# A change to a kernel

A Trainium2 kernel in raw Bass. Each change is traced through the code before it is run; then its result is given, and at the end why.

## The inputs

From the reference program:

~~~python
D_MODEL = 1024
BATCH = 1
SEQ = 256
DEPTH = 1
MEM_LEN = 256
HEAD_DIM = 64
LRU_WIDTH = D_MODEL // 2
LRU_BLOCKS = 8
LRU_BLOCK_W = LRU_WIDTH // LRU_BLOCKS
CONV_W = 4
LRU_C = 8.0
MOBA_HEADS = 4
MOBA_WIDTH = MOBA_HEADS * HEAD_DIM
MOBA_BLOCK = 256
MOBA_TOPK = 3
Q_CHUNK = 128
MEM_HEADS = 4
MEM_WIDTH = MEM_HEADS * HEAD_DIM
MIX_WIDTH = LRU_WIDTH + MOBA_WIDTH + MEM_WIDTH
IN_WIDTH = 2 * LRU_WIDTH + 3 * MOBA_WIDTH + MEM_WIDTH
D_FF = ((8 * D_MODEL // 3 + 127) // 128) * 128
NORM_EPS = 1e-6
DEPTH_2 = 2
CHUNK = 64
Q_BLOCK = 128
EPS = 1e-6
MAX_OFFSET = 4096
HG_HEADS = 4
HG_DK = 128
HG_DV = 128
HG_WIDTH = HG_HEADS * HG_DV
MLA_HEADS = 8
MLA_NOPE = 64
MLA_ROPE = 32
MLA_V = 64
MLA_Q_LORA = 384
MLA_KV_LORA = 256
MLA_DQK = MLA_NOPE + MLA_ROPE
MLA_WIDTH = MLA_HEADS * MLA_V
ROPE_BASE = 10000.0
N_EXPERTS = 16
N_GROUPS = 4
EXPERTS_PER_GROUP = N_EXPERTS // N_GROUPS
TOPK_GROUPS = 1
TOP_K = 2
D_EXPERT = 512
IN_COLS = int(sum(IN_SIZES))
_drawn_inputs = setup_inputs
def setup_inputs(seed=0):
    out = dict(first_inputs(seed))
    for name, value in second_inputs(seed + 1).items():
        if name != "x":
            out[name + "_2"] = value
    return out
def setup_inputs(seed=0):
    import zlib
    import numpy as np
    out = dict(_drawn_inputs(seed))
    spreads = {}
    factors = {'ffn1_norm': 3.167,
     'mix_norm': 4.784,
     'mem_norm': 8.0,
     'lru_a_b': 27.211,
     'lru_x_b': 21.348,
     'moba_q_norm': 6.528,
     'moba_k_norm': 4.124,
     'mem_q_norm': 5.165,
     'mem_k_norm': 8.0,
     'ffn2_norm': 3.191,
     'norm1_g_2': 4.068,
     'hg_lb_logits_2': 4.631,
     'hg_norm_g_2': 29.069,
     'q_norm_g_2': 21.704,
     'kv_norm_g_2': 19.268,
     'final_g_2': 8.724,
     'lru_conv_b': 3.359,
     'norm2_g_2': 8.0,
     'router_bias_2': 8.0}
    for name, (base, spread) in spreads.items():
        noise = np.random.default_rng([zlib.crc32(name.encode()), seed]).standard_normal(out[name].shape)
        drawn = base * np.exp(spread * noise) if base else spread * noise
        out[name] = __import__('jax').numpy.asarray(drawn.astype(out[name].dtype))
    for name, factor in factors.items():
        out[name] = (out[name] * factor).astype(out[name].dtype)
    return out
~~~

## The kernel

This version passes the check below. Parts that the changes do not touch are left out, as marked.

~~~python
from contextlib import ExitStack
import numpy as np
import concourse.bass as bass
from concourse import mybir
F32 = mybir.dt.float32
F32R = mybir.dt.float32r
I32 = mybir.dt.int32
U8 = mybir.dt.uint8
ALU = mybir.AluOpType
ACT = mybir.ActivationFunctionType
AX = mybir.AxisListType
P = 128
SEQ = 256
T = SEQ // P
D = 1024
# ... lines 16 to 25 left out
MH = 8
DQK = NOPE + ROPE
NE, NG, EPG, DE = 16, 4, 4, 512
# ... lines 29 to 43 left out
HALF, QUART = P // 2, P // 4
WIDE = (3, 6, 9, 12)
NARROW = tuple(p for p in range(1, NE) if p not in WIDE)
# ... lines 47 to 55 left out
def build(nc, a):
    ctx = ExitStack()
    with ctx:
        def sb(name, shape, dt=F32):
            return ctx.enter_context(nc.sbuf_tensor("sb_" + name, shape, dt))
        def sem(name):
            return ctx.enter_context(nc.semaphore(name))
        bank = [ctx.enter_context(nc.psum_tensor(f"bank{i}", [P, 512], F32)) for i in range(8)]
# ... lines 64 to 66 left out
        xn = sb("xn", [P, T, D])
# ... lines 68 to 72 left out
        gbc = sb("gbc", [P, D])
        ident = sb("ident", [P, P])
        ones = sb("ones", [P, P])
# ... lines 76 to 90 left out
        rope_t = sb("rope_t", [P, 12, T, 16])
        pos_i = sb("pos_i", [P, T], I32)
        ranks = sb("ranks", [P, 3, NE])
        rank = ranks[:, 0, :]
        router = sb("router", [P, KC, 32])
        rbias = sb("rbias", [P, NE])
        fits = sb("fits", [P, 8], I32)
        by_slot = sb("by_slot", [P, 8])
        w_slot = by_slot[:, 0:1]
# ... lines 100 to 105 stand in the diff
            n = int(np.prod(shape))
            assert at + n <= ARENA, (at, shape)
            v = arena[:, at:at + n]
# ... lines 109 to 188 left out
        diag = view(19008, KC, P)
# ... lines 190 to 217 left out
        put = rounded("put", 18432, SEQ)
        ye_half = view(16384, 512)
        ye_quarter = view(16384, SEQ)
# ... lines 221 to 224 left out
        rt = dist[:, :, :].rearrange("p t (a b) -> p (t a) b", b=T * NE)
        slot_no = view(24064, T * NE)
        before = view(24096, P)
# ... lines 228 to 236 left out
        def slots_of(e):
            return P if e in WIDE else QUART if e in QUARTER else HALF
        def input_of(e):
            if e == 0:
# ... lines 241 to 246 stand in the diff
        def param(tile, name, ap, n):
            at = sum(v[2] for v in rows.values() if v[0] == tile)
            rows[name] = (tile, at, n)
# ... lines 250 to 340 left out
        tiles_used = sem("tiles_used")
# ... lines 342 to 347 left out
            if kind in (512, 1024):
                return w.rearrange("p (k n) -> p k n", n=kind)
            return w[:, 0:KC * kind].rearrange("p (k n) -> p k n", k=KC)
# ... lines 351 to 360 stand in the diff
            if e == 1 and kind in FIRST[0:4]:
                return 6 + FIRST.index(kind)
            if kind in ("d0", "d1"):
                return 6 * NE - 2 + ("d0", "d1").index(kind) if e == NE - 1 else 10 + 6 * (e - 1) + ORDER.index(kind)
            return 10 + 6 * (e - 2) + ORDER.index(kind)
        def wide_tile(kind, e):
            return 6 * WIDE.index(e) + FIRST.index(kind)
# ... lines 368 to 387 left out
        def _(sp):
# ... lines 389 to 392 left out
            def load(pos, src, i=0, step=RING):
                if not (isinstance(i, int) and pos < RING):
                    sp.wait_ge(tiles_used, step * i + (pos - RING + 1))
# ... lines 396 to 405 left out
            for entry in stream:
# ... lines 407 to 410 left out
                if len(entry) == 4:
                    _, gate, up, down = entry
# ... lines 413 to 424 left out
                    def gate_up(p, e, i=0):
                        load(pos + tile_of("g0", p), half(gate, e, 0), i, STEP)
                        load(pos + tile_of("g1", p), half(gate, e, 1), i, STEP)
                        load(pos + tile_of("u1", p), half(up, e, 1), i, STEP)
                    def down_up(p, e, e_before, i=0):
                        load(pos + tile_of("u0", p), half(up, e, 0), i, STEP)
                        load(pos + tile_of("d0", p - 1), down_half(e_before, 0), i, STEP)
                        load(pos + tile_of("d1", p - 1), down_half(e_before, 1), i, STEP)
# ... lines 433 to 450 left out
                _, n, gate, up, down = entry
# ... lines 452 to 488 left out
            sp.dma_start(a["out"][0].rearrange("(t p) d -> p t d", p=P), xn[:, :, :]).then_inc(s["out_stored"], 16)
# ... lines 490 to 493 left out
            def link(ins):
                done[0] += 1
                ins.then_inc(s["pool_chain"], 1)
                pool.wait_ge(s["pool_chain"], done[0])
# ... lines 498 to 578 left out
        def _(act):
            A = act.activation
            def used(name):
                pos = place[name[0]] + name[1] if isinstance(name, tuple) else place[name]
                act.wait_ge(tiles_used, pos + 1)
# ... lines 584 to 594 left out
            def rows(t):
                norms[0] += 1
                act.wait_ge(s["inv"], norms[0])
                c = slice(512, D)
                A(xn[:, t, c], x[:, t, c], ACT.Copy, scale=stat[:, 4, t:t + 1]).then_inc(s["xn_act"], 1)
# ... lines 600 to 623 left out
            def every_token(l):
                pos0 = place[f"moe.{l}"]
                def step(e, i=0):
                    act.wait_ge(tiles_used, RING * i + (pos0 + tile_of("g1", e) + 1))
# ... lines 628 to 654 left out
            def split(name, after=None, halves=(0, 1)):
# ... lines 656 to 658 left out
                for half in halves:
                    c = slice(half * TILE // 2, (half + 1) * TILE // 2)
                    A(mix_hi(name)[:, c], ring[:, pos % RING, c], ACT.Copy).then_inc(s["mix_hi"], 1)
            def ffn_begin(name, halves=(0, 1)):
                pos = place[name]
                act.wait_ge(ring_full[pos % RING], 16 * (pos // RING + 1))
                for half in halves:
                    c = slice(half * TILE // 2, (half + 1) * TILE // 2)
                    A(w_hi[:, 0, c], ring[:, pos % RING, c], ACT.Copy).then_inc(s["w_hi"], 1)
            def ffn(name, n, base, between=None):
                pos0 = place[name]
                def split(i, q):
                    act.wait_ge(ring_full[(pos0 + q) % RING], 16 * i + 16 * ((pos0 + q) // RING + 1))
                    if q >= 2:
                        act.wait_ge(tiles_used, RING * i + (pos0 + q - 1))
                    for half in range(2):
                        c = slice(half * TILE // 2, (half + 1) * TILE // 2)
                        A(w_hi[:, q % 2, c], ring[:, (pos0 + q) % RING, c], ACT.Copy).then_inc(s["w_hi"], 1)
                def silu(i, c):
                    p = c % 2
                    act.wait_ge(tiles_used, RING * i + (pos0 + ffn_pos(n, "gate", c) + 1))
# ... lines 680 to 682 left out
                def hidden(i, c):
                    act.wait_ge(s["product"], 2 * i + (base + c + 1))
                    A(hid_hi[:, c % 2, :], small_a[:, c % 2, :], ACT.Copy).then_inc(s["hid_hi"], 1)
# ... lines 686 to 704 left out
            def sparse(l):
                pos0 = place[f"moe.{l}"]
                def consumed(kind, e, i=0):
                    act.wait_ge(tiles_used, STEP * i + (pos0 + tile_of(kind, e) + 1))
                def hi(kind, e, i=0):
# ... lines 710 to 713 left out
                    else:
                        act.wait_ge(tiles_used, STEP * i + (pos0 + tile_of(FIRST[j % 6 + 3], e) + 1 - STEP))
                    for half in range(2):
                        c = slice(half * TILE // 2, (half + 1) * TILE // 2)
                        A(moe_hi[:, j % 3, c], ring[:, at % RING, c], ACT.Copy).then_inc(s["moe_hi"], 1)
# ... lines 719 to 722 left out
                def window(e, i=0):
                    off = act.value_load(order_i[0:1, 1, bass.ds(TURN * i + e, 1)], min_val=0, max_val=T * SEQ)
                    act.wait_ge(s["w_psum"], TURN * i + (NE * l + e))
                    if e in WIDE:
                        A(pick_own, pick[:, :, bass.ds(off, P)].bitcast(F32), ACT.Copy).then_inc(s["pick_own"], 1)
                        A(xw_parts[0][:, :, :], xg[:, :, bass.ds(off, P)], ACT.Copy)
                        A(xw_wide, xg[:, :, bass.ds(off, P)], ACT.Copy).then_inc(s["wide_in"], 1)
                    else:
                        n = slots_of(e)
                        A(pick_own.rearrange("p t (a s) -> p t a s", s=n),
                          pick[:, :, bass.ds(off, n)].bitcast(F32).unsqueeze(2).broadcast_to([P, T, P // n, n]),
                          ACT.Copy).then_inc(s["pick_own"], 1)
                        A(input_of(e), xg[:, :, bass.ds(off, n)], ACT.Copy).then_inc(s["narrow_in"], 1)
                def silu(e, i=0):
                    n = 4 * slots_of(e)
                    consumed("g1", e, i)
                    if e:
                        act.wait_ge(s["m_prod"], TURN * i + (NE * l + e))
                    A(small_a[:, 0, 0:n], bank[4][:, 0:n], ACT.Silu).then_inc(s["m_silu"], 1)
                def hid_high(e, i=0):
                    act.wait_ge(s["m_hidT"], TURN * i + (NE * l + e + 1))
                    if e in WIDE:
                        A(hidT_hi, bank[4][:, :], ACT.Copy).then_inc(s["m_hid_hi"], 1)
                    else:
                        A(hidT_quarter if e in QUARTER else hidT_half, bank[4][:, 0:4 * slots_of(e)], ACT.Copy).then_inc(s["m_hid_hi"], 1)
                def ye_high(e, i=0):
                    consumed("d1", e, i)
                    if e:
                        act.wait_ge(s["scattered"], TURN * i + (NE * l + e))
                    if e in WIDE:
                        for half in range(2):
                            ins = A(ye_parts[:, 0, half * 512:(half + 1) * 512], bank[6 + half][:, :], ACT.Copy)
                    elif e in QUARTER:
                        ins = A(ye_quarter, bank[6][:, 0:SEQ], ACT.Copy)
                    else:
                        ins = A(ye_half, bank[6][:, :], ACT.Copy)
                    ins.then_inc(s["ye_hi"], 1)
                def pos_copies(b):
                    for n in range(4):
                        act.wait_ge(s["pos_bc"], 8 * l + 4 * b + n + 1)
                        A(pos_bc[:, 8 * b + 2 * n:8 * b + 2 * n + 2, :], two[n], ACT.Copy).then_inc(s["pos_out"], 1)
# ... lines 764 to 772 left out
                def half_behind_wide(e, i=0):
                    hi("d1", e - 1, i)
                    ye_high(e - 1, i)
                    window(e + 1, i)
# ... lines 777 to 784 stand in the diff
                        hi("u0", e + 1, i)
                    hid_high(e, i)
                for k in (0, 2, 4, 6):
# ... lines 788 to 792 left out
                ye_high(0)
# ... lines 794 to 798 left out
                with act.Fori(0, (NE - 4) // TURN) as i:
                    quarter(2, i)
                    wide(3, i)
# ... lines 802 to 808 stand in the diff
                    ins = A(dst[:, r, :], src(r), ACT.Exp, bias=stat[:, 4, r:r + 1], scale=scale,
                            accum_out=stat[:, 5, r:r + 1])
                return ins
# ... lines 812 to 816 left out
            for r, name in enumerate(HEAD_GAINS[0:2]):
# ... lines 818 to 823 left out
            A(xn[:, 0, :], x[:, 0, :], ACT.Square, scale=D ** -0.5, accum_out=stat[:, 0, 0:1]).then_inc(s["sq"], 4)
# ... lines 825 to 848 left out
            A(v2[:, 1], two[2], ACT.Copy).then_inc(s["v_out"], 1)
# ... lines 850 to 866 left out
            A(v2[:, 0], two[2], ACT.Copy).then_inc(s["v_out"], 1)
# ... lines 868 to 902 left out
            A(mixT[:, 6:8, :], PT_BANK[1][0][:, :].rearrange("p (a c) -> p a c", a=2), ACT.Copy).then_inc(s["mix_heads"], 1)
# ... lines 904 to 906 left out
            A(ada_rows, bank[0][:, :], ACT.Copy).then_inc(s["ada_rows"], 1)
# ... lines 908 to 911 left out
            for l in range(LAYERS):
# ... lines 913 to 927 left out
                if l == 0:
                    act.wait_ge(s["ada_turned"], 3)
                    A(ada_rows, bank[3][:, :], ACT.Copy).then_inc(s["ada_rows"], 1)
# ... lines 931 to 1027 left out
                A(oaT_parts[0][:, :, :], oaT[:, :, :], ACT.Copy).then_inc(s["oaT_hi"], 1)
                for name, after in (("br_a1", "br_b1"), ("w_out1", "br_b1"), ("w_out2", "br_a0")):
                    split(f"{name}.{l}", after=f"{after}.{l}")
                for k in range(KC):
                    if k % 2 == 0:
                        act.wait_ge(s["mergedT"], 4 * l + k // 2 + 1)
                    ins = A(mT_parts[0][:, k, :], bank[4 + k // 2][:, (k % 2) * SEQ:(k % 2 + 1) * SEQ], ACT.Copy)
                    if k % 2:
                        ins.then_inc(s["mT_act"], 1)
                split(f"w_out3.{l}", after=f"br_a1.{l}")
# ... lines 1038 to 1044 stand in the diff
                    sparse(l)
                with act.Else():
                    every_token(l)
                    if l < LAYERS - 1:
                        for name, n in SLOT_COUNTS["act"]:
                            act.sem_inc(s[name], n)
            norm()
        @block.tensor
        def _(pe):
            mm, tr = pe.matmul, pe.transpose
# ... lines 1055 to 1061 stand in the diff
                    turns[0] += 1
                order = [(t, k) for t in range(T) for k in ks]
                if turns[0] == 1:
                    order = [(t, k) for k in ks for t in range(T)]
                for t, k in order:
                    pe.wait_ge(s["xn"], T * (turns[0] - 1) + t + 1 + (turns[0] > 1))
                    if k >= KC // 2:
                        pe.wait_ge(s["xn_act"], T * (turns[0] - 1) + t + 1)
                    c = slice(512 * (k // 4) + k % 4, 512 * (k // 4 + 1), 4) if by_row else slice(k * P, (k + 1) * P)
# ... lines 1071 to 1074 left out
            def turn_memory():
                pe.wait_ge(s["xn"], 1)
# ... lines 1077 to 1087 left out
            def by_feature(name, out, x_lo, turned=None):
# ... lines 1089 to 1100 left out
                ins.then_inc(tiles_used, 1)
            def by_token(name, out, x_lo):
# ... lines 1103 to 1109 left out
                ins.then_inc(tiles_used, 1)
            def rows_parts(name, l_parts, out, start, stop, half_done=None, by_quarter=False):
                w = (ring_tile(mix_hi(name).unsqueeze(1), 0, 1024), ring_tile(w_lo, place[name], 1024))
                pe.wait_ge(s["mix_lo"], split_no[name] + 1)
                if by_quarter:
# ... lines 1115 to 1122 left out
                    ins.then_inc(tiles_used, 1)
# ... lines 1124 to 1133 left out
                ins.then_inc(tiles_used, 1)
            def mem_product(name, out):
# ... lines 1136 to 1144 left out
                ins.then_inc(tiles_used, 1)
            def rows_product(pos, lhs, out, start, stop, i=0, by_quarter=False):
# ... lines 1147 to 1155 left out
                ins.then_inc(tiles_used, 1)
            def every_token(l):
                pos0 = place[f"moe.{l}"]
                def rows(kind, e, out, kh, i=0):
                    at = pos0 + tile_of(kind, e)
                    landed(at, i)
                    w = slot_view(at, 512)
                    for j in range(4):
                        for k in range(4):
                            ins = mm(out[j // 2][:, (j % 2) * SEQ:(j % 2 + 1) * SEQ], w[:, k, j * P:(j + 1) * P],
                                     hT[:, 4 * kh + k, :], start=kh == 0 and k == 0 and j % 2 == 0,
                                     stop=kh == 1 and k == 3, skip_group_check=True)
                    ins.then_inc(tiles_used, 1)
                def down(e, i=0, first=False, last=False):
                    pe.wait_ge(s[f"full_dve.{l}"], 2 * i + (2 * e + 4))
                    h = small_b[:, :, :].rearrange("p a (b s) -> p (a b) s", b=2)
                    for kh, kind in enumerate(("d0", "d1")):
                        rows_product(pos0 + tile_of(kind, e), h[:, 2 * kh:2 * kh + 2, :], acc, first and kh == 0, last and kh == 1, i)
                def gate_up(e, i=0):
                    rows("g0", e, bank[4:6], 0, i)
                    rows("g1", e, bank[4:6], 1, i)
                    rows("u1", e, bank[6:8], 1, i)
# ... lines 1178 to 1188 left out
            def ffn(name, n, base, turned):
                pos0 = place[name]
# ... lines 1191 to 1195 left out
                def first(i, c, early=False):
# ... lines 1197 to 1199 left out
                    for b, kind in enumerate(("gate", "up")):
# ... lines 1201 to 1211 left out
                        ins.then_inc(tiles_used, 1)
                def second(i, c, start=False, stop=False):
# ... lines 1214 to 1223 left out
                    ins.then_inc(tiles_used, 1)
# ... lines 1225 to 1239 left out
            def sparse(l):
                pos0 = place[f"moe.{l}"]
# ... lines 1242 to 1259 left out
                def rows(kind, e, out, kh, i=0):
                    if e not in WIDE:
                        if e:
                            pe.wait_ge(s["narrow_in"], 2 * i + (len(NARROW) * l + NARROW.index(e) + 1))
                        else:
                            pe.wait_ge(s["xg_act"], (KC // 2) * l + 2 * kh + 2)
                            pe.wait_ge(s["xg_dve"], (KC // 2) * l + 2 * kh + 2)
                        w = whole(kind, e, 512, i)
                        m, xw = slots_of(e), input_of(e)
                        for k in range(4):
                            for c in range(P // m):
                                ins = mm(out[c * m:(c + 1) * m, 0:4 * m], xw[:, 4 * kh + k, :],
                                         w[:, k, c * 4 * m:(c + 1) * 4 * m], start=kh == 0 and k == 0, stop=kh == 1 and k == 3)
                        ins.then_inc(tiles_used, 1)
                        return
                    pe.wait_ge(s["wide_lo"], i + (len(WIDE) * l + WIDE.index(e) + 1))
                    w = parts(kind, e, 512, i)
                    for k in range(4):
                        for m, (xp, wp) in enumerate(PARTS):
                            ins = mm(out[:, :], xw_parts[xp][:, 4 * kh + k, 0:P], w[wp][:, k, :],
                                     start=kh == 0 and k == 0 and m == 0, stop=kh == 1 and k == 3 and m == 2)
                    ins.then_inc(tiles_used, 1)
                def weights(e, i=0):
                    if e:
                        pe.wait_ge(s["pick_own"], TURN * i + ((NE - 1) * l + e))
                        if e - 1 in WIDE:
                            pe.wait_ge(s["m_hid_lo"], i + (len(WIDE) * l + WIDE.index(e - 1) + 1))
                        else:
                            pe.wait_ge(s["m_hid_hi"], TURN * i + (NE * l + e))
                    for t in range(T):
                        if e:
                            ins = mm(bank[4][:, 0:1], pick_own[:, t, :], comb[:, t, bass.ds(TURN * i + e, 1)], start=t == 0, stop=t == T - 1)
                        else:
                            for c in range(2):
                                ins = mm(bank[4][c * HALF:(c + 1) * HALF, 0:1], pick[:, t, 0:HALF].bitcast(F32),
                                         rt[:, 15, t * NE:t * NE + 1], start=t == 0, stop=t == T - 1)
                    ins.then_inc(s["w_psum"], 1)
                def down(e, i=0):
                    pe.wait_ge(s["m_hid_hi"], TURN * i + (NE * l + e + 1))
                    if e not in WIDE:
                        if e in QUARTER:
                            for kh, kind in enumerate(("d0", "d1")):
# ... lines 1302 to 1307 left out
                                ins.then_inc(tiles_used, 1)
                            return
                        h = hidT_half.rearrange("p (j s) -> p j s", j=2)
                        for kh, kind in enumerate(("d0", "d1")):
# ... lines 1312 to 1316 left out
                            ins.then_inc(tiles_used, 1)
                        return
                    pe.wait_ge(s["m_hid_lo"], i + (len(WIDE) * l + WIDE.index(e) + 1))
                    h = [z.rearrange("p (k s) -> p k s", k=4) for z in (hidT_hi, hidT_lo)]
                    for kh, kind in enumerate(("d0", "d1")):
# ... lines 1322 to 1327 left out
                        ins.then_inc(tiles_used, 1)
                def scatter(e, i=0, first=False, last=False):
                    pe.wait_ge(s["put"], TURN * i + (NE * l + e + 1))
                    pe.wait_ge(s["ye_hi"], TURN * i + (NE * l + e + 1))
                    if e in WIDE:
                        pe.wait_ge(s["ye_lo"], i + (len(WIDE) * l + WIDE.index(e) + 1))
                    if e in QUARTER:
                        for n in range(2):
                            for t in range(T):
# ... lines 1337 to 1343 stand in the diff
                                ins.then_inc(s["put_round"], 1)
                                pe.wait_ge(s["put_round"], i + (len(QUARTER) * l + QUARTER.index(e) + 1))
                        ins.then_inc(s["scattered"], 1)
                        return
                    for t in range(T):
                        if e in WIDE:
                            for hl in range(2):
                                for half in range(2):
                                    ins = mm(acc[2 * t + half][:, :], put[:, t * P:(t + 1) * P], ye_parts[:, hl, half * 512:(half + 1) * 512],
                                             start=first and hl == 0, stop=last and hl == 1)
                        else:
                            for c in range(2):
                                ins = mm(acc[2 * t + c][:, :], put_narrow[c * HALF:(c + 1) * HALF, t * P:(t + 1) * P],
                                         ye_half[c * HALF:(c + 1) * HALF, :], start=first, stop=last)
                    ins.then_inc(s["scattered"], 1)
                def turn_hidden(e, i=0):
                    pe.wait_ge(s["m_prod"], TURN * i + (NE * l + e + 1))
                    for j in range(slots_of(e) // QUART):
                        ins = tr(bank[4][:, j * P:(j + 1) * P], hid[:, j * P:(j + 1) * P], ident[:, :])
                    ins.then_inc(s["m_hidT"], 1)
                def spread(b):
                    for n in range(4):
                        if b:
                            pe.wait_ge(s["pos_out"], 8 * l + n + 1)
# ... lines 1368 to 1370 left out
                        ins.then_inc(s["pos_bc"], 1)
                def gate_up(e, i=0):
                    pe.wait_ge(s["w_slot"], TURN * i + (NE * l + e + 1))
# ... lines 1374 to 1385 stand in the diff
                weights(0)
                pe.wait_ge(s["xg_act"], (KC // 2) * (l + 1))
                order_rows(l, bank[6])
                pe.wait_ge(s["xg_dve"], (KC // 2) * l + 1)
                rows("u0", 0, bank[5], 0)
                gate_up(0)
# ... lines 1392 to 1404 left out
                rows("u0", 1, bank[5], 0)
                spread(1)
                pe.wait_ge(s["posT"], 4 * (l + 1))
                weights(1)
                gate_up(1)
                pe.wait_ge(s["pos_out"], 8 * l + 8)
                scatter(0, first=True)
                turn_hidden(1)
# ... lines 1413 to 1420 stand in the diff
                pe.sem_inc(s["acc_quarter"], 1)
            def ada_sums(l, out):
                pe.wait_ge(s["ada_sum"], ADA_OPS * (l + 1))
                for n, (row, half) in enumerate((4 * q + r, half) for q in range(3) for half in range(2) for r in range(4)):
# ... lines 1425 to 1435 left out
            def keep_clock(n):
                for _ in range(n):
                    mm(bank[7][:, :], ones[:, :], x[:, 0, 0:512], start=True, stop=True)
            def gate_rows(run, out):
                pe.wait_ge(s["diag"], run)
# ... lines 1441 to 1455 left out
            pe.wait_ge(s["product"], n1)
# ... lines 1457 to 1541 left out
            for l in range(LAYERS):
# ... lines 1543 to 1572 left out
                for n in range(2):
# ... lines 1574 to 1580 left out
                    ins.then_inc(tiles_used, 1)
# ... lines 1582 to 1721 left out
                keep_clock(3)
                pe.wait_ge(s["member"], run)
                pe.wait_ge(s["slot_patterns"], run)
                member = rt[:, 14, :]
                pe.wait_ge(s["gbc"], 2 * l + 2)
                twice = member[:, 0:NE].unsqueeze(1).broadcast_to([P, 2, NE])
                mm(bank[1][:, NE:3 * NE].rearrange("p (a e) -> p a e", a=2), ones[:, :], twice, start=True, stop=False,
# ... lines 1729 to 1738 stand in the diff
                    for t in range(T):
                        ins = tr(bank[2][0:NE, t * P:(t + 1) * P], rt[:, 15, t * NE:(t + 1) * NE], ident[:, :])
                    ins.then_inc(s[f"full_pe.{l}"], 1)
# ... lines 1742 to 1749 left out
                    pe.sem_inc(s["acc_quarter"], 4)
                    if l < LAYERS - 1:
                        for name, n in SLOT_COUNTS["pe"]:
                            pe.sem_inc(s[name], n)
# ... lines 1754 to 1756 left out
        def _(v):
            done = [0]
            def link(ins):
                done[0] += 1
                ins.then_inc(s["dve_chain"], 1)
                v.wait_ge(s["dve_chain"], done[0])
            ts, tt, stt, cp = v.tensor_scalar, v.tensor_tensor, v.scalar_tensor_tensor, v.tensor_copy
            M, AD = ALU.mult, ALU.add
            def used(name):
                v.wait_ge(tiles_used, place[name] + 1)
# ... lines 1767 to 1782 left out
            def mean_square(t):
                squares[0] += 1
                roots[0] += 1
                v.wait_ge(s["sq"], 2 * squares[0])
                stt(stat[:, 2, t:t + 1], stat[:, 0, t:t + 1], EPS, stat[:, 1, t:t + 1], AD, AD).then_inc(s["ms"], 1)
            def scale_of(t):
# ... lines 1789 to 1797 left out
                ts(xn[:, t, c], x[:, t, c], inv, None, M).then_inc(s["xn"], 1)
# ... lines 1799 to 1823 left out
            def every_token(l):
                pos0 = place[f"moe.{l}"]
                def step(e, i=0):
                    v.wait_ge(s[f"full_act.{l}"], i + (e + 2))
                    v.wait_ge(tiles_used, RING * i + (pos0 + tile_of("u1", e) + 1))
# ... lines 1829 to 1838 left out
                v.wait_ge(tiles_used, pos0 + 6 * NE)
# ... lines 1840 to 1871 left out
            def ffn(name, n, base, between=()):
                pos0 = place[name]
# ... lines 1874 to 1880 left out
                def product(i, c):
                    p = c % 2
                    v.wait_ge(s["silu"], 2 * i + (base + c + 1))
                    v.wait_ge(tiles_used, RING * i + (pos0 + ffn_pos(n, "up", c) + 1))
                    tt(small_a[:, p, :], small_a[:, p, :], bank[5 + 2 * p][:, :], M).then_inc(s["product"], 1)
# ... lines 1886 to 1934 left out
            def sparse(l):
                pos0 = place[f"moe.{l}"]
                def lo(kind, e, i=0):
                    slot, j = (pos0 + tile_of(kind, e)) % RING, wide_tile(kind, e)
                    for half in range(2):
                        v.wait_ge(s["moe_hi"], 12 * i + (12 * len(WIDE) * l + 2 * j + half + 1))
# ... lines 1941 to 1947 left out
                def wide_input(e, i=0):
                    v.wait_ge(s["wide_in"], i + (len(WIDE) * l + WIDE.index(e) + 1))
                    tt(xw_parts[1][:, :, :], xw_wide, xw_parts[0][:, :, :].bitcast(F32), ALU.subtract).then_inc(s["wide_lo"], 1)
                def weights(e, i=0):
                    v.wait_ge(s["w_psum"], TURN * i + (NE * l + e + 1))
                    cp(w_slot, bank[4][:, 0:1]).then_inc(s["w_slot"], 1)
                def product(e, i=0):
                    n = 4 * slots_of(e)
                    v.wait_ge(s["w_slot"], TURN * i + (NE * l + e + 1))
                    v.wait_ge(s["m_silu"], TURN * i + (NE * l + e + 1))
                    v.wait_ge(tiles_used, STEP * i + (pos0 + tile_of("u1", e) + 1))
                    stt(hid[:, 0:n], small_a[:, 0, 0:n], w_slot, bank[5][:, 0:n], M, M).then_inc(s["m_prod"], 1)
                def hid_low(e, i=0):
                    v.wait_ge(s["m_hid_hi"], TURN * i + (NE * l + e + 1))
                    tt(hidT_lo, bank[4][:, :], hidT_hi.bitcast(F32), ALU.subtract).then_inc(s["m_hid_lo"], 1)
                def puts(e, i=0):
                    if e:
                        v.wait_ge(s["scattered"], TURN * i + (NE * l + e))
                    else:
# ... lines 1967 to 1972 stand in the diff
                        c = slice(half * 512, (half + 1) * 512)
                        ins = tt(ye_parts[:, 1, c], bank[6 + half][:, :], ye_parts[:, 0, c].bitcast(F32), ALU.subtract)
                    ins.then_inc(s["ye_lo"], 1)
                def wide(e, i=0):
                    weights(e, i)
                    puts(e - 1, i)
# ... lines 1979 to 1990 left out
                def quarter(e, i=0):
                    weights(e, i)
                    puts(e - 1, i)
                    if e + 1 in WIDE:
                        wide_input(e + 1, i)
                    product(e, i)
                    if e + 1 in WIDE:
                        lo("u0", e + 1, i)
# ... lines 1999 to 2003 left out
                cp(sel_r[0:NE, :, :], turned_order[0:NE, :].unsqueeze(2).broadcast_to([NE, NE, P])).then_inc(s["posT"], 1)
# ... lines 2005 to 2010 left out
                weights(1)
                puts(0)
                product(1)
                with v.Fori(0, (NE - 4) // TURN) as i:
                    quarter(2, i)
# ... lines 2016 to 2023 stand in the diff
                v.wait_ge(s["acc_quarter"], quarters[0])
            def add_to_x(scale, whole_done, out=acc):
                for t, half in ((0, 0), (0, 1), (1, 0), (1, 1)):
                    if t and half:
                        mean_square(0)
                        whole_done()
                    else:
# ... lines 2031 to 2036 stand in the diff
                        mean_square(0)
                        whole_done()
                    else:
                        quarter_done()
                    c = slice(half * 512, (half + 1) * 512)
                    link(tt(xn[:, t, c], acc[2 * t + half][:, :], gbc[:, c], M))
                    tt(x[:, t, c], x[:, t, c], xn[:, t, c], AD).then_inc(s["x"], 1)
# ... lines 2044 to 2051 left out
            def gate_diag(l, c0):
                tt(diag[:, :, :], ident[:, :].unsqueeze(1).broadcast_to([P, KC, P]),
                   modc[:, l, c0:c0 + KC].unsqueeze(2).broadcast_to([P, KC, P]), M).then_inc(s["diag"], 1)
            def gate_copy(run, scale, src):
# ... lines 2056 to 2058 left out
                ins.then_inc(s["gbc"], 1)
# ... lines 2060 to 2102 left out
            def memory_rows():
                v.wait_ge(s["mem_in"], 16)
                normalise(memx, memn).then_inc(s["xn"], 1)
            n1 = DFF // FB
            ffn("ffn1", n1, 0, (memory_rows,))
            add_to_x(0.5, lambda: v.wait_ge(tiles_used, place["ffn1"] + 3 * n1))
# ... lines 2109 to 2176 left out
            tt(rows_.rearrange("p (r c) -> p r c", c=HD), qk_flat.rearrange("p (r c) -> p r c", c=HD),
               stat[:, 3, 0:32].unsqueeze(2).broadcast_to([P, 32, HD]), M).then_inc(s["mix_step_dve"], 1)
# ... lines 2179 to 2238 left out
            add_to_x(0.5, lambda: v.wait_ge(tiles_used, place["ffn2"] + 3 * n1))
            scale = DK ** -0.5
            v.wait_ge(s["patterns"], 2)
            for l in range(LAYERS):
# ... lines 2243 to 2353 left out
                for n, L in enumerate(LEVELS):
# ... lines 2355 to 2370 left out
                    if 4 <= n < 7:
                        v.wait_ge(s["mla_s"], 3 * l + n - 3)
                        if n == 4:
                            scores, r0 = p_first, 0
# ... lines 2375 to 2377 left out
                        else:
                            h0 = 4 * (n - 5)
                            scores, r0 = p_second[:, h0:h0 + 4, :], MH + h0
# ... lines 2381 to 2385 left out
                        negative_max(scores, r0, MH if n == 4 else 4, DQK ** -0.5).then_inc(s["mla_max"], 1)
# ... lines 2387 to 2416 left out
                tt(oa_flat.rearrange("p (r c) -> p r c", c=P), oa_flat.rearrange("p (r c) -> p r c", c=P),
                   stat[:, 3, 0:8].unsqueeze(2).broadcast_to([P, 8, P]), M).then_inc(s["oa_rows"], 1)
# ... lines 2419 to 2439 left out
                for t in range(T):
# ... lines 2441 to 2448 left out
                    tt(merged[:, t, :], merged[:, t, :], xn[:, t, :], AD).then_inc(s["merged"], 1)
# ... lines 2450 to 2461 left out
                v.wait_ge(s["gbc"], 2 * l + 1)
                add_gated_to_x(lambda: used(f"w_out3.{l}"))
                both_scales()
                v.wait_ge(s["xn"], 2 * (5 + 2 * l) + 1)
                v.wait_ge(s["xn_act"], 2 * (5 + 2 * l))
                cp(as_rows(xn_parts[0][:, :, :]), by_row(xn[:, :, :])).then_inc(s["xn_hi"], 1)
                turn(6 + 2 * l, hT, lambda k: modp[:, 1, k:k + 1], lambda k: modp[:, 0, k:k + 1])
# ... lines 2469 to 2475 stand in the diff
                def rg(n):
                    return rt[:, n, :].rearrange("p (g e) -> p g e", e=EPG)
                link(tt(r(1), r(0), rbias[:, :].unsqueeze(1).broadcast_to([P, T, NE]), AD))
                b_ = rg(1)
                p6 = rt[:, 2:4, :].rearrange("p a b -> p (a b)")[:, 0:6 * T * NG].rearrange("p (g k) -> p g k", k=6)
# ... lines 2481 to 2493 left out
                mx = rt[:, 6, 0:T]
                gsel = rt[:, 7, 0:T * NG].rearrange("p (t g) -> p t g", t=T)
                first_best(gs, NG, rank[:, 0:NG], mx, gsel, rt[:, 8, 0:T * NG].rearrange("p (t g) -> p t g", t=T))
                gm = rt[:, 7, 0:T * NG].unsqueeze(2).broadcast_to([P, T * NG, EPG])
                link(tt(rg(9), rg(1), gm, M))
                link(ts(rt[:, 7, 0:T * NG], rt[:, 7, 0:T * NG], -1.0, -NEG, AD, M))
                link(tt(rg(9), rg(9), gm, AD))
                first_best(r(9), NE, rank[:, :], mx, r(10), r(11))
                link(stt(r(12), r(10), 2 * NEG, r(9), M, AD))
                first_best(r(12), NE, rank[:, :], mx, r(13), r(11))
                tt(r(14), r(13), r(10), AD).then_inc(s["member"], 1)
                v.wait_ge(s["member"], run)
# ... lines 2506 to 2513 stand in the diff
                v.max(most, count[:, 1:NE])
                link(v.tensor_tensor_scan(off_f[:, 0, :], ones[:, 0:NE], count, 0.0, M, AD))
                tt(rt[:, 5, 8:9], most[:, len(WIDE):len(WIDE) + 1], count[:, 0:1], ALU.max)
                ts(rt[:, 5, 16:16 + NE - 1], count[:, 1:NE], float(QUART), None, ALU.is_gt)
                link(tt(off_f[:, 1, :], off_f[:, 0, :], count, ALU.subtract))
                v.tensor_reduce(rt[:, 5, 10:11], rt[:, 5, 16:16 + NE - 1], AX.X, AD)
                ts(rt[:, 5, 9:10], most[:, 0:1], float(P), None, ALU.is_le)
                link(stt(rows3(own), rows3(bank[1][:, 0:2 * NE]), 1.0, off_f[:, 1:2, :].broadcast_to([P, T, NE]), AD, AD))
                link(stt(rt[:, 5, 11:12], rt[:, 5, 10:11], float(len(WIDE) + N_HALF), rt[:, 5, 9:10], ALU.is_le, M))
                stt(fits[:, 0:1], rt[:, 5, 8:9], float(HALF), rt[:, 5, 11:12], ALU.is_le, M).then_inc(s["fits"], 1)
# ... lines 2524 to 2548 left out
                with v.Else():
                    order_row(bank[3])
                    cp(sel[0:NE, :, :], turned_order[0:NE, :].unsqueeze(2).broadcast_to([NE, NE, P]))
# ... lines 2552 to 2555 left out
                        ins = cp(cb[:, 2 * n:2 * n + 2, :].rearrange("p a b -> p (a b)"), bank[n][:, :])
                    ins.then_inc(s[f"full_dve.{l}"], 1)
                    v.wait_ge(s[f"full_dve.{l}"], 2)
# ... lines 2559 to 2568 stand in the diff
            v.wait_ge(s["small_loads"], SMALL_IN + 16)
            tt(xn[:, :, :], xn[:, :, :], fin.unsqueeze(1).broadcast_to([P, T, D]), M).then_inc(s["out_ready"], 1)
_INS = ["x", "mem", "ffn1_norm", "ffn1_w_in", "ffn1_w_out", "mix_norm", "mem_norm", "w_in", "lru_conv_w", "lru_conv_b",
# ... lines 2572 to 2588 left out
~~~

## The check

Each version is built for the chip and then run in the instruction-level simulator with its race detector on. The run must end, and the outputs must be finite and agree with the reference within bounds. A version can fail by a data race, a semaphore race, a deadlock, NaN or inf, wrong values, a read of memory that it has not written, or a refusal by the build. The simulator fills memory that was never written with NaN and refuses most reads of bytes that still belong to an earlier tile.

## Change 1, to the kernel above

~~~diff
--- before.py
+++ after.py
@@ -100,6 +100,7 @@
         slot_col = by_slot[:, 4:5]
         half_col = by_slot[:, 5:6]
         quarter_col = by_slot[:, 6:7]
+        gate_quarters = sb("gate_quarters", [P, SEQ])
         arena_at = nc.sbuf_base
         arena = sb("arena", [P, ARENA])
         def view(at, *shape):
@@ -241,6 +242,7 @@
                 return xg[:, :, 0:HALF]
             return xw_half if e not in QUARTER else xw_last if e == NE - 1 else xw_quarter
         acc = bank[0:4]
+        QUARTERS = ((0, 0), (0, 1), (1, 0), (1, 1))
         IN_BANK = [bank[n] for n in (4, 5, 0, 1, 2, 3, 6, 7)]
         two = [b[:, :].rearrange("p (a c) -> p a c", a=2) for b in bank]
         rows, row_loads = {}, []
@@ -351,10 +353,10 @@
         MIX_STEP = dict(lru_xb=1, qkn=2, qk_dve=3, mem_pT_out=4, lru_m2=5, mix_lru=6)
         SLOT_COUNTS = dict(
             act=(("xg_act", KC // 2), ("moe_hi", 12 * len(WIDE)), ("pick_own", NE - 1),
-                 ("wide_in", len(WIDE)), ("narrow_in", len(NARROW)), ("m_silu", NE), ("m_hid_hi", NE), ("ye_hi", NE), ("pos_out", NE // 2)),
+                 ("wide_in", len(WIDE)), ("narrow_in", len(NARROW)), ("m_silu", NE), ("m_hid_hi", NE), ("ye_hi", NE - 2), ("pos_out", NE // 2)),
             pe=(("gathered", KC), ("pos_turned", 2), ("pos_bc", NE // 2), ("w_psum", NE), ("m_hidT", NE), ("scattered", NE), ("put_round", len(QUARTER))),
             v=(("xg_dve", KC // 2), ("moe_lo", 6 * len(WIDE)), ("wide_lo", len(WIDE)), ("posT", 4), ("w_slot", NE),
-               ("m_prod", NE), ("m_hid_lo", len(WIDE)), ("put", NE), ("ye_lo", len(WIDE))))
+               ("m_prod", NE), ("m_hid_lo", len(WIDE)), ("put", NE), ("ye_lo", len(WIDE)), ("ye_hi", 2), ("weighed", 1)))
         def tile_of(kind, e):
             if e == 0:
                 return FIRST.index(kind)
@@ -777,8 +779,8 @@
                     silu(e, i)
                     hid_high(e, i)
                 def quarter(e, i=0):
-                    ye_high(e - 1, i)
                     if e < NE - 1:
+                        ye_high(e - 1, i)
                         window(e + 1, i)
                     silu(e, i)
                     if e + 1 in WIDE:
@@ -802,7 +804,6 @@
                     half_behind_wide(4, i)
                 quarter(14)
                 quarter(15)
-                ye_high(15)
             def softmax_exp(event, run, src, dst, rows_, scale):
                 act.wait_ge(s[event], run)
                 for r in rows_:
@@ -1038,7 +1039,9 @@
                 norm()
                 turn(6 + 2 * l, hT, lambda k: modp[:, 1, k:k + 1], lambda k: modp[:, 0, k:k + 1])
                 act.wait_ge(s["logits"], run)
-                A(rt[:, 0, :], bank[2][:, 0:T * NE], ACT.Sigmoid).then_inc(s["scores"], 1)
+                A(rt[:, 0, :], bank[2][:, 0:T * NE], ACT.Sigmoid).then_inc(s["router_act"], 1)
+                act.wait_ge(s["router_pe"], 2 * run)
+                A(gate_quarters[:, :], bank[0][:, 0:SEQ], ACT.Copy).then_inc(s["router_act"], 1)
                 act.wait_ge(s["fits"], run)
                 fits_ = act.value_load(fits[0:1, 0:1], min_val=0, max_val=1)
                 with act.If(fits_):
@@ -1055,7 +1058,6 @@
             def landed(pos, i=0):
                 pe.wait_ge(ring_full[pos % RING], 16 * i + 16 * (pos // RING + 1))
             PARTS = ((0, 0), (0, 1), (1, 0))
-            QUARTERS = ((0, 0), (0, 1), (1, 0), (1, 1))
             turns = [0]
             def turn(ks=range(KC), by_row=False):
                 if ks[0] == 0:
@@ -1337,7 +1339,7 @@
                                 for half in range(2):
                                     c = 2 * half + n
                                     ins = mm(acc[2 * t + half][:, n * SEQ:(n + 1) * SEQ], put_narrow[c * QUART:(c + 1) * QUART, t * P:(t + 1) * P],
-                                             ye_quarter[c * QUART:(c + 1) * QUART, :], start=first, stop=last and n == 1)
+                                             ye_quarter[c * QUART:(c + 1) * QUART, :], start=first and n == 0, stop=last and n == 1)
                                     if last and n == 1 and (t, half) != QUARTERS[-1]:
                                         ins.then_inc(s["acc_quarter"], 1)
                             if n == 0:
@@ -1374,12 +1376,12 @@
                     rows("g0", e, bank[4], 0, i)
                     rows("g1", e, bank[4], 1, i)
                     rows("u1", e, bank[5], 1, i)
-                def expert(e, i=0):
+                def expert(e, i=0, group_ends=False):
                     rows("u0", e, bank[5], 0, i)
                     weights(e, i)
                     down(e - 1, i)
                     gate_up(e, i)
-                    scatter(e - 1, i)
+                    scatter(e - 1, i, last=group_ends)
                     turn_hidden(e, i)
                 gather()
                 pe.wait_ge(s["xg_act"], (KC // 2) * l + 1)
@@ -1413,8 +1415,14 @@
                 with pe.Fori(0, (NE - 4) // TURN) as i:
                     for e in (2, 3, 4):
                         expert(e, i)
-                expert(14)
-                expert(15)
+                expert(14, group_ends=True)
+                rows("u0", 15, bank[5], 0)
+                weights(15)
+                down(14)
+                gate_up(15)
+                pe.wait_ge(s["weighed"], 2 * l + 2)
+                scatter(14, first=True)
+                turn_hidden(15)
                 down(NE - 1)
                 scatter(NE - 1, last=True)
                 pe.wait_ge(s["scattered"], NE * (l + 1))
@@ -1729,10 +1737,14 @@
                    skip_group_check=True)
                 mm(bank[1][:, 0:2 * NE], before, member, start=False, stop=False, skip_group_check=True)
                 mm(bank[1][:, 2 * NE:3 * NE], ones[:, :], member[:, NE:2 * NE], start=False, stop=True, skip_group_check=True)\
-                    .then_inc(s["counts"], 1)
-                keep_clock(4)
+                    .then_inc(s["router_pe"], 1)
+                keep_clock(2)
+                for c in range(4):
+                    ins = mm(bank[0][c * QUART:(c + 1) * QUART, 0:SEQ], ones[:, 0:QUART], diag[:, 2 * c:2 * c + 2, :], start=True, stop=True)
+                ins.then_inc(s["router_pe"], 1)
                 pe.wait_ge(s["fits"], run)
-                pe.wait_ge(s["combine"], run)
+                pe.wait_ge(s["router_act"], 2 * run)
+                pe.wait_ge(s["weighed"], 2 * l + 1)
                 fits_ = pe.value_load(fits[0:1, 0:1], min_val=0, max_val=1)
                 with pe.If(fits_ < 1):
                     order_rows(l, bank[3])
@@ -1967,6 +1979,11 @@
                         v.wait_ge(s["pos_out"], 8 * l + 8)
                     out, slots = (put[:, :], slot_col) if e in WIDE else (put_narrow, quarter_col if e in QUARTER else half_col)
                     ts(out, pos_bc[:, bass.ds(TURN * i + e, 1), :], slots, None, ALU.is_equal).then_inc(s["put"], 1)
+                def ye_gated(e):
+                    v.wait_ge(s["router_act"], 2 * l + 2)
+                    v.wait_ge(tiles_used, pos0 + tile_of("d1", e) + 1)
+                    v.wait_ge(s["scattered"], NE * l + e)
+                    tt(ye_quarter, bank[6][:, 0:SEQ], gate_quarters[:, :], M).then_inc(s["ye_hi"], 1)
                 def ye_low(e, i=0):
                     v.wait_ge(s["ye_hi"], TURN * i + (NE * l + e + 1))
                     for half in range(2):
@@ -2016,8 +2033,21 @@
                     wide(3, i)
                     half_behind_wide(4, i)
                 quarter(14)
-                quarter(15)
-                puts(NE - 1)
+                v.wait_ge(s["scattered"], NE * l + 14)
+                for n, (t, half) in enumerate(QUARTERS):
+                    ins = tt(xn[:, t, half * 512:(half + 1) * 512], acc[n][:, :], gbc[:, half * 512:(half + 1) * 512], M)
+                ins.then_inc(s["weighed"], 1)
+                weights(15)
+                puts(14)
+                v.wait_ge(s["weighed"], 2 * l + 2)
+                for t, half in QUARTERS:
+                    c = slice(half * 512, (half + 1) * 512)
+                    ins = tt(x[:, t, c], x[:, t, c], xn[:, t, c], AD)
+                link(ins)
+                ye_gated(14)
+                product(15)
+                puts(15)
+                ye_gated(15)
             quarters = [0]
             def quarter_done():
                 quarters[0] += 1
@@ -2031,6 +2061,13 @@
                         quarter_done()
                     xs = x[:, t, half * 512:(half + 1) * 512]
                     stt(xs, out[2 * t + half][:, :], scale, xs, M, AD).then_inc(s["x"], 1)
+            def add_whole_to_x():
+                for t, half in ((0, 0), (0, 1), (1, 0), (1, 1)):
+                    if t and half:
+                        mean_square(0)
+                    quarter_done()
+                    c = slice(half * 512, (half + 1) * 512)
+                    tt(x[:, t, c], x[:, t, c], acc[2 * t + half][:, :], AD).then_inc(s["x"], 1)
             def add_gated_to_x(whole_done):
                 for t, half in ((0, 0), (0, 1), (1, 0), (1, 1)):
                     if t and half:
@@ -2469,7 +2506,7 @@
                 gate_copy(2 * l + 2, 1.0, bank[0:2])
                 v.wait_ge(s["logit_groups"], run)
                 cp(small_a[:, 0, 0:SEQ], bank[3][:, 0:SEQ]).then_inc(s["logit_rows"], 1)
-                v.wait_ge(s["scores"], run)
+                v.wait_ge(s["router_act"], 2 * l + 1)
                 v.wait_ge(s["slot_patterns"], run)
                 def r(n):
                     return rt[:, n, :].rearrange("p (t e) -> p t e", t=T)
@@ -2506,8 +2543,8 @@
                 link(tt(r(13), r(14), r(0), M))
                 link(v.tensor_reduce(mx, r(13), AX.X, AD))
                 link(v.reciprocal(mx, mx))
-                tt(r(15), r(13), mx.unsqueeze(2).broadcast_to([P, T, NE]), M).then_inc(s["combine"], 1)
-                v.wait_ge(s["counts"], run)
+                tt(r(15), r(13), mx.unsqueeze(2).broadcast_to([P, T, NE]), M).then_inc(s["weighed"], 1)
+                v.wait_ge(s["router_pe"], 2 * l + 1)
                 rows3 = lambda z: z.rearrange("p (t e) -> p t e", t=T)
                 count = bank[1][:, 2 * NE:3 * NE]
                 most = rt[:, 5, 0:8]
@@ -2559,10 +2596,13 @@
                     v.wait_ge(s["xn_lo"], run)
                     v.wait_ge(s[f"full_act.{l}"], 1)
                     every_token(l)
+                    for q in range(4):
+                        c = slice(q % 2 * 512, (q % 2 + 1) * 512)
+                        link(tt(acc[q][:, :], acc[q][:, :], gbc[:, c], M))
                     if l < LAYERS - 1:
                         for name, n in SLOT_COUNTS["v"]:
                             v.sem_inc(s[name], n)
-                add_gated_to_x(quarter_done)
+                add_whole_to_x()
             both_scales()
             v.wait_ge(s["xn"], 17)
             v.wait_ge(s["xn_act"], 16)
~~~

### Trace

1. The diff, hunk by hunk:
- a new SBUF tensor `gate_quarters` [128, 256];
- `QUARTERS` moves from the tensor block to `build` scope;
- `SLOT_COUNTS`: `ye_hi` becomes 14 on act plus 2 on v, and `weighed` 1 on v is added;
- act `quarter`: `ye_high(e - 1)` moves under `e < NE - 1`, and the final `ye_high(15)` is dropped;
- act router: `scores` becomes `router_act`, and a copy of bank 0 into `gate_quarters` is added;
- PE quarter scatter: `start=first and n == 0`;
- PE `expert` gains `group_ends`, and experts 14 and 15 are rewritten;
- PE router: `counts` becomes `router_pe`, four matmuls from `diag` go into bank 0, and the waits change;
- DVE: `ye_gated`, a new tail in `sparse`, `add_whole_to_x`, renamed waits, and a gated `acc` in the Else.

2. Space and names. `gate_quarters` takes 1024 bytes per partition; the total cannot be formed from the printed lines. `QUARTERS` is defined before every engine block. The lines that fill `s` are left out, so the creation of `router_act`, `router_pe` and `weighed` is not visible.

3. Is the new gate layout right? `diag[:, k, :]` is the identity times `modc[..., k]`, so ones.T @ `diag[:, 2c:2c+2, :]` puts gate columns 256c to 256c+255 on all 32 rows of quadrant c. The scatter uses `c = 2 * half + n` and writes columns 512*half + 256*n = 256c. For c = 3 that is half 1, n 1, columns 768 to 1023. The layouts agree. Each matmul has M = 32, its own quadrant and `start=True`, so none clears another's bits. The output is written as 2-D [32, 256] against a moving [128, 2, 128]; both hold 256 elements. Whether the builder insists on equal ranks is not shown.

4. Who holds bank 0 at that point? PE has passed `gbc >= 2l+2`, so the DVE copy from `bank[0:2]` is over. Act waits `router_pe >= 2*run` and copies; PE then waits `router_act >= 2*run` before its next work. With run = l+1 these are 2 in layer 0 and 4 in layer 1, matching two increments a layer. DVE waits `router_pe >= 2l+1` for the counts, and the PE order makes counts the first increment. Closed.

5. Is `diag` still intact when PE reads it after the counts? It lies at arena columns 19008 to 20031. The visible neighbours (`put` 18432 to 18687, ye views 16384 onward, `slot_no` 24064) miss it. Act waits `router_pe` before it enters the sparse branch, so its writes are ordered. DVE waits only for the counts before `fits` and the sparse start; a DVE write there into 19008 to 20031 with no wait on later PE work would race. The views and lines 2524 to 2548 that decide it are left out; this remains a risk, not a finding.

6. Does `weighed` count correctly? Per layer: the combine product makes 2l+1, the four `xn` products make 2l+2. PE waits 2l+1 before the If and 2l+2 before `scatter(14, first=True)`. In the Else, layer 0 adds 1 by `sem_inc`, so layer 1 starts from 2 either way. Only DVE increments it.

7. `ye_hi` now has two incrementing engines. Act does experts 0 to 13, giving 16l+14. `ye_gated(14)` waits `scattered >= 16l+14`, which scatter(13) reaches only after `ye_hi >= 16l+14`; so DVE's 15 and 16 follow act's 14. Layer 1's first act increment follows norm, which depends on DVE's `x` increments after `sparse`. In the Else act adds 14 and v adds 2, and v's precede `add_whole_to_x`. No wait can be met by the wrong one.

8. Can the tail deadlock? PE expert(14) reaches scatter(13) with `put` from DVE `puts(13)` and `ye_hi` from act `ye_high(13)`. DVE passes 16l+14 and weighs. PE goes on: turn_hidden(14), u0 of 15, weights(15) after act's window(15) and hid_high(14). DVE weights(15) gets `w_psum` 16l+16, then releases gate_up(15) through `w_slot`. puts(14) gives `put` 16l+15. down(14) precedes gate_up(15) on PE, so d1 of 14 is consumed and `ye_gated(14)` gives 16l+15. product(15) follows `silu(15)`, which needs only `m_prod` 16l+15 and g1. scatter(14) then sets `scattered` 16l+15, which puts(15) and ye_gated(15) need; scatter(15) gets both. No cycle.

9. Does the second accumulation group keep its sums? `expert(14)` ends the first group with `last`; 13 is not a quarter expert by the loop pattern, so it makes no `acc_quarter` increment. Scatter(14), n = 0, starts and clears each whole bank; the Trainium skill's PSUM page says a `first_mm` matmul clears the bank's bits, and later unflagged writes overwrite where clear. So n = 1 overwrites columns 256 to 511 and leaves n = 0 alone, and scatter(15) adds to both. Had n = 1 also started, the n = 0 bits would have gone; the changed condition prevents that.

10. PSUM conflicts. DVE reads `acc` after `scattered` 16l+14, and PE touches banks 4, 5 and 6 until `weighed` 2l+2. Row tiles c = 0, 2 then 1, 3 into one bank are separated by `put_round`, and scatter(14) from scatter(15) by `scattered` and `ye_hi`. Bank 6: down(15) follows scatter(14), which waited for ye_gated(14)'s read. `tt` has one PSUM and one SBUF input, and the fp32 in-place writes of `acc` in the Else are legal and linked, after `tiles_used >= pos0 + 6 * NE`.

11. `xn` and `x` written early. The `xn` products come after scatter(13), long after the gather and the turns on PE. `x` is read by `keep_clock`, which is earlier in PE order than scatter(13). The wait on `weighed` closes the read of `xn` after its writes, and `link(ins)` on the last add closes `x` for `add_whole_to_x`. Whether another view shares `xn` during the experts is left out.

12. Values. First group times `gbc` plus gated 14 and 15 equals the gated whole; the final add is ungated. The Else multiplies `acc` by `gbc` before the same add. `gbc` is copied with scale 1.0, so `gate_quarters` unscaled agrees. The act's dropped `ye_high(14)` and `(15)` are both replaced on DVE.

13. Forecast: no printed line shows a fault. The riskiest access is the late `diag` read, whose ordering against DVE's first sparse writes is unseen. The riskiest visible one is scatter(14)'s restart of `acc`, closed by `pe.wait_ge(s["weighed"], 2 * l + 2)`. A pass is the likelier result, with a data race next.

Verdict before the run: it passes the check (chance of passing: 70 in 100).

### Result

The version deadlocked.

~~~text
DeadlockException: Deadlock detected!
simulate(): machine quiescent with 35 timeline(s) still parked — deadlock:
  core 0 I-1200: parked on SemWait { wait: SyncWait { sync_type: semaphore, id: 113, ant_name: Some("x"), wait_mode: sem_ge_imm, wait_value: Some(24), wait_reg: None }, receive_overhead_ns: 35 }
  core 0 I-12099: parked on SemWait { wait: SyncWait { sync_type: semaphore, id: 254, ant_name: Some("dve_chain"), wait_mode: sem_ge_imm, wait_value: Some(193), wait_reg: None }, receive_overhead_ns: 7 }
[cut]
~~~

## Trying a fix

The message parks one wait at `dve_chain` >= 193 and another at `x` >= 24; the list is cut, and the engines' names are not printed. Only the DVE's `link` waits on `dve_chain`. It raises `done[0]` while the code is built, so both branches raise it, but only one branch runs. Change 1 put `link(ins)` into `sparse` (1 increment) and four `link(tt(...))` calls into the Else. Each layer therefore adds 5 to the wait values, while the sparse branch delivers 1 and the Else 4. A later link can never be satisfied. The `x` wait likely needs adds of layer 1 behind it. A repair must make both branches end on one count. Linking only the last of four independent products, and reusing the sparse link's number in the Else, does so without extra increments and keeps both completion waits.

~~~diff
--- before.py
+++ after.py
@@ -2597,7 +2597,9 @@
                     v.wait_ge(s[f"full_act.{l}"], 1)
                     every_token(l)
+                    done[0] -= 1
                     for q in range(4):
                         c = slice(q % 2 * 512, (q % 2 + 1) * 512)
-                        link(tt(acc[q][:, :], acc[q][:, :], gbc[:, c], M))
+                        ins = tt(acc[q][:, :], acc[q][:, :], gbc[:, c], M)
+                    link(ins)
                     if l < LAYERS - 1:
                         for name, n in SLOT_COUNTS["v"]:
~~~

If the number before the branches is N, the sparse branch and the Else now each deliver and await N + 1, and later links continue from there in both layers. The four Else products touch different banks, and the last one's completion covers the earlier ones on the in-order DVE. This assumes that no left-out line in either branch links. No space is added. The late `diag` read could still show as a race that the deadlock hid, so a pass is likely but not certain. Chance of passing: 77 in 100.

The patched version passed the check.

The pass confirms that counting the links of both sides, of which a run performs one side only, was the deadlock. Equal numbers of links would not have been enough: without `done[0] -= 1` the count would still be one too high in each layer. The try's "the Else 4" is the number traced: in change 1 the Else's first `link` would already wait for N + 2 with N + 1 delivered, so a run of the Else would park there. It does not say which side ran, and the patched version was not run on a chip. The patch cures the fault and gives up no part of the change. `done[0] -= 1` is right only while `sparse` links exactly once. That no left-out line in either branch links remains, as the forecast says, an assumption.

## Why change 1 failed

`link` bakes its wait value in while the program is written, when both sides of a runtime branch are traced; a run performs the increments of one side only. Before the change the printed lines of `sparse` and of the Else held no `link`; the Else closed its copies with `full_dve`, a separate semaphore. The rule comes from the code. A chip would hang too: the Trainium skill's page on debugging hangs lists unsatisfiable semaphore waits as a cause (not run).

The trace in hindsight. Step 11 failed: "`link(ins)` on the last add closes `x`"; step 10 likewise accepted the Else writes as "legal and linked". Both treated `link` as an ordering device and never counted `dve_chain`. Steps 6 and 7 balanced `weighed` and `ye_hi` over the two sides, and step 8 concluded "No cycle", but the semaphore behind `link` was skipped.

Step 10's "c = 0, 2 then 1, 3" is the issue order over the banks of both halves. Within one bank, `c = 2 * half + n` gives c = 0 then 1 for half 0, and 2 then 3 for half 1. `put_round` separates the two in each bank.

The late `diag` read, left as a risk in step 5, is not altered in the patched version, which passed with the race detector on.

To carry over. When a change adds a call to a helper that counts increments in Python inside a runtime If or Else, count its semaphore on each side separately: the baked-in count includes both sides, the run only one.
